# One transformer block with attention, convolution, gated feed-forward and embedding gate

A Trainium2 kernel in Tile, and a series of changes to it. Each change is traced through the code, then its result is given.

The kernel runs one layer over 512 tokens as a single list of weight chunks: `run` loads each chunk on the sync queue, splits it into a high and a low fp32r part in `prep`, and multiplies it on TensorE into the five `mm` banks. A `Group` forms three split products per tile. A `Pair`, used for the 44 pairs of up-projection tiles, forms seven products from four weight quarters, and accumulating DMAs issued from GpSimd build the sums of quarters in place in `raw[2]` and `raw[0]`. Attention, convolution, normalisation and the later part of several evictions run as generators that `pump` advances between chunks, with their tiles in the 75 slots of tag `"a"`. The framework orders accesses to each tile as the code writes them and reuses a slot once its tile's last reader has finished.

## The inputs

The reference program's inputs, by name, type and shape:

~~~text
x: float32 [1, 512, 2048]
p: float32 [1, 1, 512, 256]
g_mix: float32 [1, 2048]
w_in: float32 [1, 2048, 9216]
lam_q1: float32 [1, 64]
lam_k1: float32 [1, 64]
lam_q2: float32 [1, 64]
lam_k2: float32 [1, 64]
g_subln: float32 [1, 128]
w_attn_br: float32 [1, 1024, 2048]
conv_w: float32 [1, 31, 1024]
conv_b: float32 [1, 1024]
ln_g: float32 [1, 1024]
ln_b: float32 [1, 1024]
w_conv_br: float32 [1, 1024, 2048]
w_o: float32 [1, 2048, 2048]
g_ffn: float32 [1, 2048]
w_up: float32 [1, 2048, 11264]
ffn_conv_w: float32 [1, 3, 11264]
ffn_conv_b: float32 [1, 11264]
w_down: float32 [1, 5632, 2048]
g_ple: float32 [1, 2048]
w_ple_gate: float32 [1, 2048, 2048]
w_ple_proj: float32 [1, 256, 2048]
g_final: float32 [2048]
~~~

## The kernel

This version passes the check below.

~~~python
from contextlib import ExitStack
import numpy as np
import concourse.bacc as bacc
import concourse.bass as bass
import concourse.tile as tile
from concourse import mybir
from concourse.bass_utils import run_bass_kernel_spmd
from concourse.masks import make_identity
F32 = mybir.dt.float32
F32R = mybir.dt.float32r
AF = mybir.ActivationFunctionType
ALU = mybir.AluOpType
AX = mybir.AxisListType
P = 128
S = 512
D = 2048
KD = D // P
NH = 8
CC = 1024
KC = CC // P
CK = 31
DFF = 5632
KF = DFF // P
PLE = 256
EPS = 1e-6
LN_EPS = 1e-5
LAM_INIT = 0.8 - 0.6
AHEAD = 16.0
OUTS = [[2 * g, 2 * g + 1, 2 * g + 8, 2 * g + 9] for g in range(4)]
PARTS = [12, 12, 12, 8]
H = S // 2
LEFT, RIGHT = slice(0, H), slice(H, S)
ORDER = [1, 5, 6, 2, 7, 3, 4]
CUTS = [5, 1, 2, 6, 7, 3, 4]
ALL, TOK_A, TOK_B = slice(0, S), slice(0, 256), slice(256, S)
CB = 6
KEPT = 4
WARM = 8
OUT = [2, 4, 4, 4, 2]
SLOTS = 75
RAWS = 7
C_GFFN, C_GPLE, C_GFIN = 0, 16, 32
C_CW = 48
C_CB = C_CW + KC * CK
C_LG = C_CB + KC
C_LB = C_LG + KC
C_FW = C_LB + KC
C_FB = C_FW + 2 * KF * 3
C_GS = C_FB + 2 * KF
C_LAM = C_GS + 1
NPAR = C_LAM + 256
class Group:
    def __init__(self, w, rhs, evict, tok=False, before=None, ns=ALL, keep=None):
        self.ns = ns
        self.w, self.rhs, self.evict, self.tok, self.before = w, rhs, evict, tok, before
        self.n = w.shape[0]
        self.nm = w.shape[3] // P
        self.keep = keep
class Pair:
    n = 7
    def __init__(self, w, rhs, evict, before=None, after=None):
        self.w, self.rhs, self.evict, self.before, self.after = w, rhs, evict, before, after
        self.kh = w.shape[2]
        self.raw, self.cut, self.ps, self.c = {}, {}, {}, {}
class Kernel:
    def __init__(self, tc, ctx, t):
        self.tc, self.nc, self.t = tc, tc.nc, t
        pool = lambda name, bufs, **k: ctx.enter_context(tc.tile_pool(name=name, bufs=bufs, **k))
        self.const = pool("const", 1)
        self.slots = pool("slots", SLOTS)
        self.wraw = pool("wraw", RAWS)
        self.whi = pool("whi", 4)
        self.wlo = pool("wlo", 4)
        self.small = pool("small", 4)
        self.mm = pool("mm", 5, space=bass.MemoryType.PSUM)
        self.aux = pool("aux", 3, space=bass.MemoryType.PSUM)
        self.dram = pool("dram", 1, space=bass.MemoryType.DRAM)
        self.bg = []
    def A(self, dt=F32):
        return self.slots.tile([P, S], dt, tag="a", name="a")
    def X(self):
        return self.aux.tile([P, S], F32, tag="x", name="x")
    def sm(self, n=4, tag="s"):
        return self.small.tile([P, n], F32, tag=tag + str(n), name="sm")
    def D(self, name):
        return self.dram.tile([P, S], F32, tag=name, name=name)
    def load(self, out, in_):
        self.tc.keep_in_program_order(self.nc.sync.dma_start(out=out, in_=in_))
    def add_bg(self, gen, rate=1):
        self.bg.append((gen, rate))
        return gen
    def pump(self):
        for item in list(self.bg):
            gen, rate = item
            for _ in range(rate):
                try:
                    next(gen)
                except StopIteration:
                    self.bg.remove(item)
                    break
    def drain(self, gen):
        for item in list(self.bg):
            if item[0] is gen:
                for _ in gen:
                    pass
                if item in self.bg:
                    self.bg.remove(item)
    def split(self, src, scale=None):
        nc = self.nc
        hi, lo = self.A(F32R), self.A(F32R)
        if scale is None:
            nc.scalar.activation(hi, src, AF.Copy)
            nc.vector.tensor_tensor(lo, src, hi.bitcast(F32), op=ALU.subtract)
        else:
            nc.scalar.activation(hi, src, AF.Copy, scale=scale)
            nc.vector.scalar_tensor_tensor(lo, src, scale, hi.bitcast(F32), op0=ALU.mult, op1=ALU.subtract)
        return hi, lo
    def operands(self, T, q, b1, b2):
        nc = self.nc
        def put(p, src, sign=1.0):
            t = T[p][q] = self.A(F32R)
            if sign == 1.0:
                nc.scalar.activation(t[:, LEFT], src, AF.Copy)
                nc.vector.tensor_tensor(t[:, RIGHT], src, t.bitcast(F32)[:, LEFT], op=ALU.subtract)
            else:
                nc.scalar.activation(t[:, LEFT], src, AF.Copy, scale=sign)
                nc.vector.scalar_tensor_tensor(t[:, RIGHT], src, sign, t.bitcast(F32)[:, LEFT], op0=ALU.mult, op1=ALU.subtract)
        u, v = self.A(), self.A()
        nc.vector.tensor_tensor(u[:, LEFT], b1[:, LEFT], b1[:, RIGHT], op=ALU.subtract)
        nc.vector.tensor_tensor(v[:, LEFT], u[:, LEFT], b2[:, RIGHT], op=ALU.add)
        nc.vector.tensor_tensor(u[:, RIGHT], b2[:, RIGHT], b1[:, RIGHT], op=ALU.subtract)
        nc.vector.tensor_tensor(v[:, RIGHT], v[:, LEFT], b2[:, LEFT], op=ALU.subtract)
        put(1, b1[:, LEFT])
        yield
        put(2, b2[:, LEFT])
        yield
        put(6, v[:, LEFT], -1.0)
        yield
        put(5, u[:, LEFT])
        yield
        put(7, u[:, RIGHT])
        yield
        put(3, b2[:, RIGHT])
        yield
        put(4, v[:, RIGHT])
        yield
    def ones_times(self, parts):
        ps = self.X()
        for n, x in enumerate(parts):
            ins = self.nc.tensor.matmul(ps, lhsT=self.onesr, rhs=x, start=n == 0, stop=n == 1)
            if n == 0:
                self.tc.keep_in_program_order(ins)
        return ps
    def colsum(self, acc):
        nc = self.nc
        parts = self.split(acc)
        yield from self.rest(2)
        ps, d, ss = self.ones_times(parts), self.A(), self.sm()
        for j in range(4):
            nc.vector.tensor_tensor(d[:, j * P:(j + 1) * P], ps[:, j * P:(j + 1) * P], self.ident, op=ALU.mult)
        nc.vector.tensor_reduce(ss, d.rearrange("p (a b) -> p a b", a=4), axis=AX.X, op=ALU.add)
        return ss
    def rest(self, n):
        for _ in range(n):
            yield
    def colsum_now(self, acc, js):
        nc = self.nc
        ps = self.X()
        for n, j in enumerate(js):
            nc.tensor.matmul(ps[:, n:n + 1], lhsT=acc[:, j * P:(j + 1) * P], rhs=self.ones[:, 0:1], start=True, stop=True)
        return ps[:, 0:len(js)]
    def rsqrt(self, ss, scale, eps, n=4):
        nc = self.nc
        v, r, a, r2 = (self.sm(n) for _ in range(4))
        nc.vector.tensor_scalar(v, ss, scale, eps, op0=ALU.mult, op1=ALU.add)
        nc.gpsimd.tensor_tensor(r, v, self.mhalf[:, :n], op=ALU.pow)
        nc.vector.scalar_tensor_tensor(a, v, -0.5, r, op0=ALU.mult, op1=ALU.mult)
        nc.vector.tensor_tensor(a, a, r, op=ALU.mult)
        nc.vector.scalar_tensor_tensor(r2, a, 1.5, r, op0=ALU.add, op1=ALU.mult)
        return r2
    def diag(self, r, n):
        nc = self.nc
        d = self.A()
        for j in range(n):
            nc.vector.tensor_scalar(d[:, j * P:(j + 1) * P], self.ident, r[:, j:j + 1], None, op0=ALU.mult)
        return d
    def bcast(self, r, n=4):
        parts = self.split(self.diag(r, 4))
        yield from self.rest(n)
        b = self.A()
        self.nc.scalar.activation(b, self.ones_times(parts), AF.Copy)
        return b
    def bcast_now(self, r, n):
        d, ps = self.diag(r, n), self.X()
        self.nc.tensor.matmul(ps[:, :n * P], lhsT=self.ones, rhs=d[:, :n * P], start=True, stop=True)
        return ps
    def square_add(self, src, acc):
        nc = self.nc
        if acc is None:
            acc = self.A()
            nc.scalar.activation(acc, src, AF.Square)
        else:
            q = self.A()
            nc.scalar.activation(q, src, AF.Square)
            nc.vector.tensor_tensor(acc, acc, q, op=ALU.add)
        return acc
    def run(self, groups):
        nc = self.nc
        chunks = [(g, c) for g in groups for c in range(g.n)]
        raws, preps, tiles = {}, {}, {}
        begun, new = set(), []
        work = [g.kh * 0.347 if isinstance(g, Pair) else 1.36 * g.nm for g, _ in chunks]
        def cut(hi, lo, w):
            nc.scalar.activation(hi, w, AF.Copy)
            nc.vector.tensor_tensor(lo, w, hi.bitcast(F32), op=ALU.subtract)
        def dma(i, kks=(slice(0, 2),)):
            if i < len(chunks):
                g, c = chunks[i]
                if isinstance(g, Pair):
                    h = {5: 2, 1: 0, 2: 1, 4: 3}.get(CUTS[c])
                    if h is not None:
                        g.raw[h] = self.wraw.tile([P, g.kh, P], F32, tag="w", name="wraw")
                        self.load(out=g.raw[h], in_=g.w[h])
                    return
                if i not in raws:
                    raws[i] = self.wraw.tile([P, 2, S], F32, tag="w", name="wraw")
                for kk in kks:
                    self.load(out=raws[i][:, kk, :g.nm * P], in_=g.w[c][:, kk])
        def loads(i):
            t, j = 0.0, i + 1
            while j < len(chunks) and t < AHEAD and j < i + 7:
                if j not in begun:
                    begun.add(j)
                    new.append(j)
                    dma(j)
                t += work[j]
                j += 1
        def add(g, to, h):
            nc.gpsimd.dma_start(out=g.raw[to], in_=g.w[h], accum_op=ALU.add)
        firsts = []
        def sums():
            while firsts:
                add(firsts.pop(), 2, 3)
            firsts.extend(chunks[j][0] for j in new if isinstance(chunks[j][0], Pair) and chunks[j][1] == 0)
            new.clear()
        def prep(i, kks=(slice(0, 2),)):
            if i >= len(chunks):
                return
            g, c = chunks[i]
            if isinstance(g, Pair):
                hi = self.whi.tile([P, g.kh, P], F32R, tag="w", name="whi")
                lo = self.wlo.tile([P, g.kh, P], F32R, tag="w", name="wlo")
                p = CUTS[c]
                while c == 0 and (firsts or new):
                    sums()
                cut(hi, lo, g.raw[{5: 2, 6: 2, 3: 2, 1: 0, 7: 0, 2: 1, 4: 3}[p]])
                g.cut[p] = hi, lo
                if p in (5, 1, 6):
                    add(g, *{5: (2, 0), 1: (0, 2), 6: (2, 1)}[p])
                return
            raw = raws[i]
            n = g.nm * P
            if g.keep is not None and c < KEPT:
                preps[i] = [self.A(F32R) for _ in range(2)], [self.A(F32R) for _ in range(2)]
                for hi, lo, w in zip(*preps[i], (raw[:, 0], raw[:, 1])):
                    cut(hi, lo, w)
                return
            if i not in preps:
                tiles[i] = (self.whi.tile([P, 2, S], F32R, tag="w", name="whi"),
                            self.wlo.tile([P, 2, S], F32R, tag="w", name="wlo"))
                preps[i] = [[x[:, kk] for kk in range(2)] for x in tiles[i]]
            hi, lo = tiles[i]
            for kk in kks:
                cut(hi[:, kk, :n], lo[:, kk, :n], raw[:, kk, :n])
        loadx = self.start(dma, prep)
        begun.update(range(3))
        cuts = 1
        for i, (g, c) in enumerate(chunks):
            for _ in range(2):
                next(loadx, None)
            sums()
            loads(i)
            while cuts < min(i + (3 if isinstance(g, Pair) else 2), len(chunks) - 1):
                cuts += 1
                prep(cuts)
            raws.pop(i, None)
            tiles.pop(i, None)
            if c == 0 and g.before:
                g.before()
            if isinstance(g, Pair):
                self.pair_step(g, c)
                self.pump()
                continue
            if c == 0:
                g.ps = [self.mm.tile([P, S], F32, tag="m", name="m") for _ in range(g.nm)]
            wh, wl = preps.pop(i)
            if g.keep is not None:
                g.keep.append((wh, wl))
            for kk in range(2):
                k = 2 * c + kk
                st, sp = k == 0, k == 2 * g.n - 1
                for m in range(g.nm):
                    self.products(g, m, k, wh[kk], wl[kk], st, sp)
            if c == g.n - 1:
                g.evict(g.ps)
            self.pump()
        g = self.again
        for m in range(g.nm):
            g.ps[m] = self.mm.tile([P, S], F32, tag="m", name="m")
            for k in range(2 * g.n):
                wh, wl = g.keep[k // 2]
                self.products(g, m, k, wh[k % 2], wl[k % 2], k == 0, k == 2 * g.n - 1)
                if k % 4 == 3:
                    self.pump()
            g.evict(m, g.ps[m])
    def pair_step(self, g, c):
        nc, p = self.nc, ORDER[c]
        name = {1: "b", 6: "b", 7: "b", 4: "b", 2: "a", 5: "c", 3: "c"}[p]
        new = name not in g.ps
        if new:
            g.ps[name] = self.mm.tile([P, S], F32, tag="m", name="m")
        ps = g.ps[name]
        hi, lo = g.cut.pop(p)
        for k in range(g.kh):
            t = g.rhs(p, k)
            nc.tensor.matmul(ps, lhsT=hi[:, k], rhs=t, start=new and k == 0, stop=False, skip_group_check=True)
            nc.tensor.matmul(ps[:, LEFT], lhsT=lo[:, k], rhs=t[:, LEFT], start=False, stop=k == g.kh - 1, skip_group_check=True)
        if p in (1, 6, 5, 4):
            x = g.c[p] = self.A()
            nc.scalar.activation(x, ps, AF.Copy)
        elif p == 2:
            nc.vector.tensor_tensor(g.c[1], ps, g.c[1], op=ALU.add)
        elif p == 7:
            nc.vector.tensor_tensor(g.c[5], ps, g.c[5], op=ALU.add)
        else:
            nc.vector.tensor_tensor(g.c[6], ps, g.c[6], op=ALU.add)
        if p == 4:
            g.evict(g.c[1], g.c[6], g.c[4], g.c[5])
        if g.after:
            g.after(c)
    def products(self, g, m, k, wh, wl, first, last):
        nc = self.nc
        xh, xl = g.rhs(k)
        ms = slice(m * P, (m + 1) * P)
        if g.tok:
            a = ((xh[:, ms], wh), (xh[:, ms], wl), (xl[:, ms], wh))
        else:
            a = ((wh[:, ms], xh[:, g.ns]), (wh[:, ms], xl[:, g.ns]), (wl[:, ms], xh[:, g.ns]))
        out = g.ps[m] if g.tok else g.ps[m][:, :g.ns.stop - g.ns.start]
        for n, (l, r) in enumerate(a):
            nc.tensor.matmul(out, lhsT=l, rhs=r, start=first and n == 0, stop=last and n == 2)
    def start(self, dma, prep):
        nc, t = self.nc, self.t
        gm = self.const.tile([P, KD], F32, name="gm")
        nc.scalar.dma_start(out=gm, in_=t["g_mix"])
        warm = self.const.tile([P, 1], F32, name="warm")
        nc.vector.memset(warm, 0.0)
        nc.scalar.activation(warm, warm, AF.Exp)
        z, ps = self.A(F32R), self.X()
        nc.vector.memset(z.bitcast(F32), 0.0)
        for _ in range(WARM):
            nc.tensor.matmul(ps, lhsT=z[:, :P], rhs=z, start=True, stop=True)
        self.xs, xr = [], []
        def load(k):
            xr.append(self.A())
            self.load(out=xr[k], in_=t["xT"][:, k, :])
            self.xs.append(self.split(xr[k], gm[:, k:k + 1]))
        def rest():
            for k in range(4, KD):
                load(k)
                yield
        for kk in range(2):
            load(kk)
            dma(0, [kk])
            prep(0, [kk])
        for k in range(2, 4):
            load(k)
        for i in range(1, 3):
            dma(i)
            if i < 2:
                prep(i)
        self.ident = self.const.tile([P, P], F32, name="ident")
        make_identity(nc, self.ident)
        self.ones = self.const.tile([P, P], F32, name="ones")
        nc.gpsimd.memset(self.ones, 1.0)
        self.onesr = self.const.tile([P, P], F32R, name="onesr")
        nc.vector.tensor_copy(self.onesr, self.ones)
        self.mhalf = self.const.tile([P, 4], F32, name="mhalf")
        nc.gpsimd.memset(self.mhalf, -0.5)
        self.par = self.const.tile([P, NPAR], F32, name="par")
        def stats():
            acc = None
            for k in range(KD):
                while len(xr) <= k:
                    yield
                if k == 8:
                    self.constants()
                acc = self.square_add(xr[k], acc)
                xr[k] = None
                if k < 6 or k % 2:
                    yield
            ss = yield from self.colsum(acc)
            self.r1 = self.rsqrt(ss, 1.0 / D, EPS)
            self.rb1 = yield from self.bcast(self.r1)
        self.g_stats = self.add_bg(stats())
        return rest()
    def constants(self):
        nc, t = self.nc, self.t
        self.load(out=self.par, in_=t["par"])
        self.dist = self.const.tile([P, S], F32, name="dist")
        nc.gpsimd.iota(self.dist, pattern=[[-1, S]], base=384, channel_multiplier=1, allow_small_or_imprecise_dtypes=True)
        nc.gpsimd.affine_select(out=self.dist, in_=self.dist, pattern=[[-1, S]], compare_op=ALU.is_ge, fill=1e37, base=384, channel_multiplier=1)
        lp, ls = self.const.tile([P, 128], F32, name="lamp"), self.sm(2)
        for c in range(2):
            o = C_LAM + 128 * c
            nc.vector.tensor_tensor(lp[:, 64 * c:64 * c + 64], self.par[:, o:o + 64], self.par[:, o + 64:o + 128], op=ALU.mult)
        nc.vector.tensor_reduce(ls, lp.rearrange("p (a b) -> p a b", a=2), axis=AX.X, op=ALU.add)
        le = self.sm(2)
        nc.scalar.activation(le, ls, AF.Exp)
        self.nlam = self.const.tile([P, 1], F32, name="nlam")
        nc.vector.tensor_tensor(self.nlam, le[:, 1:2], le[:, 0:1], op=ALU.subtract)
        nc.vector.tensor_scalar(self.nlam, self.nlam, -LAM_INIT, None, op0=ALU.add)
        self.gsub = self.const.tile([P, 1], F32, name="gsub")
        nc.vector.tensor_scalar(self.gsub, self.col(C_GS), 1.0 - LAM_INIT, None, op0=ALU.mult)
    def col(self, c):
        return self.par[:, c:c + 1]
    def attention(self):
        nc = self.nc
        units = [(h, i) for h in range(NH) for i in range(4)]
        live = {}
        def scores(h, i):
            q, (kh, kl) = self.q[h], self.k[h]
            w = (i + 1) * P
            if i == 0:
                bias = self.A()
                nc.scalar.activation(bias, self.dist, AF.Copy, scale=-8.0 * 2.0 ** -(h + 1))
                live[h] = bias, self.sm(4, "ss"), self.A()
            bias = live[h][0]
            nm, sums, rc = self.sm(2, "nm"), self.sm(2, "su"), self.sm(2, "rc")
            es = []
            for c in range(2):
                s = self.X()
                n = max(w, 256)
                nc.tensor.matmul(s[:, :n], lhsT=q[c][:, i * P:(i + 1) * P], rhs=kh[c][:, :n], start=True, stop=False)
                nc.tensor.matmul(s[:, :n], lhsT=q[c][:, i * P:(i + 1) * P], rhs=kl[c][:, :n], start=False, stop=True)
                e = self.A()
                nc.vector.tensor_tensor_reduce(out=e[:, :w], in0=s[:, :w], in1=bias[:, 384 - i * P:S], scale=-0.125, scalar=3.0e38,
                                               op0=ALU.add, op1=ALU.min, accum_out=nm[:, c:c + 1])
                nc.scalar.activation(e[:, :w], e[:, :w], AF.Exp, scale=-1.0, bias=nm[:, c:c + 1], accum_out=sums[:, c:c + 1])
                es.append(e)
            nc.vector.reciprocal(rc, sums)
            nc.vector.tensor_tensor(rc[:, 1:2], rc[:, 1:2], self.nlam, op=ALU.mult)
            nc.vector.tensor_scalar(es[0][:, :w], es[0][:, :w], rc[:, 0:1], None, op0=ALU.mult)
            nc.vector.scalar_tensor_tensor(es[0][:, :w], es[1][:, :w], rc[:, 1:2], es[0][:, :w], op0=ALU.mult, op1=ALU.add)
            live[h, i] = es[0]
        def transposes(h, i):
            a = live.pop((h, i))
            w = (i + 1) * P
            ps, at = self.X(), self.A()
            for b in range(i + 1):
                nc.tensor.transpose(out=ps[:, b * P:(b + 1) * P], in_=a[:, b * P:(b + 1) * P], identity=self.ident)
            nc.scalar.activation(at[:, :w], ps[:, :w], AF.Copy)
            live[h, i] = at
        def values(h, i):
            at = live.pop((h, i))
            ps = self.X()
            hv = slice((h % 4) * P, (h % 4 + 1) * P)
            for b in range(i + 1):
                nc.tensor.matmul(ps[:, :P], lhsT=at[:, b * P:(b + 1) * P], rhs=self.v[h // 4][b][:, hv], start=b == 0, stop=b == i)
            _, ss, o = live[h]
            oi = o[:, i * P:(i + 1) * P]
            nc.scalar.activation(oi, ps[:, :P], AF.Copy)
            sq = self.small.tile([P, P], F32, tag="sq", name="sq")
            nc.scalar.activation(sq, oi, AF.Square, accum_out=ss[:, i:i + 1])
        def finish(h):
            _, ss, o = live.pop(h)
            r = self.rsqrt(ss, 1.0 / P, EPS)
            for i in range(4):
                oi = o[:, i * P:(i + 1) * P]
                nc.vector.tensor_scalar(oi, oi, r[:, i:i + 1], None, op0=ALU.mult)
            yield
            ps, of = self.X(), self.A()
            for i in range(4):
                nc.tensor.transpose(out=ps[:, i * P:(i + 1) * P], in_=o[:, i * P:(i + 1) * P], identity=self.ident)
            nc.scalar.activation(of, ps, AF.Copy, scale=self.gsub)
            self.os[h] = self.split(of)
        fin = []
        n = step = 0
        pend = []
        while n < len(units) or pend or fin:
            for f in list(fin):
                try:
                    next(f)
                except StopIteration:
                    fin.remove(f)
            for p in list(pend):
                age = step - p[0]
                if age == 2:
                    transposes(*p[1])
                if age == 4:
                    values(*p[1])
                    pend.remove(p)
                    if p[1][1] == 3:
                        fin.append(finish(p[1][0]))
            if n < len(units) and units[n][0] in self.q:
                scores(*units[n])
                pend.append((step, units[n]))
                n += 1
            step += 1
            yield
    def conv(self):
        nc = self.nc
        ys = []
        for ct in range(KC):
            while ct not in self.us:
                yield
            u, y = self.us.pop(ct), self.A()
            w = C_CW + ct * CK
            nc.scalar.activation(y, u, AF.Identity, scale=self.col(w + CK - 1), bias=self.col(C_CB + ct))
            for k in range(CK - 2, -1, -1):
                s = CK - 1 - k
                nc.vector.scalar_tensor_tensor(y[:, s:], u[:, :S - s], self.col(w + k), y[:, s:], op0=ALU.mult, op1=ALU.add)
                yield
            ys.append(y)
        acc = self.A()
        nc.vector.tensor_tensor(acc, ys[0], ys[1], op=ALU.add)
        for y in ys[2:]:
            nc.vector.tensor_tensor(acc, acc, y, op=ALU.add)
            yield
        ss = yield from self.colsum(acc)
        mu = self.sm()
        nc.vector.tensor_scalar(mu, ss, 1.0 / CC, None, op0=ALU.mult)
        mb = yield from self.bcast(mu, CB)
        yield
        acc = None
        for y in ys:
            nc.vector.tensor_tensor(y, y, mb, op=ALU.subtract)
            acc = self.square_add(y, acc)
            yield
            yield
        ss = yield from self.colsum(acc)
        rb = yield from self.bcast(self.rsqrt(ss, 1.0 / CC, LN_EPS), CB)
        yield
        for ct, y in enumerate(ys):
            nc.vector.scalar_tensor_tensor(y, y, self.col(C_LG + ct), rb, op0=ALU.mult, op1=ALU.mult)
            sg = self.A()
            nc.scalar.activation(sg, y, AF.Sigmoid, bias=self.col(C_LB + ct))
            nc.vector.scalar_tensor_tensor(y, y, self.col(C_LB + ct), sg, op0=ALU.add, op1=ALU.mult)
            yield
            yield
            self.cs[ct] = self.split(y)
            yield
            yield
    def build(self):
        nc, t = self.nc, self.t
        wi = t["w_in"]
        groups = []
        self.q, self.k, self.v = {}, {}, {}
        self.os, self.us, self.cs = {}, {}, {}
        rhs_x = lambda k: self.xs[k]
        def ev_v(half):
            def f(ps):
                vs = [self.A() for _ in ps]
                if half == 0:
                    for v, p in zip(vs, ps):
                        nc.scalar.activation(v, p, AF.Copy)
                else:
                    scale_v(vs, ps)
                self.v[half] = vs
            return f
        def scale_v(vs, src):
            for tb in range(4):
                nc.vector.tensor_scalar(vs[tb], src[tb], self.r1[:, tb:tb + 1], None, op0=ALU.mult)
        def scaled(ps, rb):
            a = self.A()
            nc.vector.tensor_tensor(a, ps, rb, op=ALU.mult)
            return a
        def ev_qk(h0):
            def f(ps):
                if h0 == 0:
                    self.drain(self.g_stats)
                    scale_v(self.v[0], self.v[0])
                z = [scaled(p, self.rb1) for p in ps]
                self.add_bg(heads(h0, z))
            return f
        def heads(h0, z):
            top, bot = slice(0, 64), slice(64, P)
            parts = []
            for j in range(2):
                q, k = z[j], z[2 + j]
                sq, kh, kl = ([self.A(F32R) for _ in range(2)] for _ in range(3))
                ql = self.A(F32R)
                for c, r in enumerate((top, bot)):
                    nc.scalar.activation(sq[c][r], q[r], AF.Copy)
                    nc.vector.tensor_tensor(ql[r], q[r], sq[c].bitcast(F32)[r], op=ALU.subtract)
                    nc.scalar.activation(kh[c][r], k[r], AF.Copy)
                    nc.vector.tensor_tensor(kl[c][r], k[r], kh[c].bitcast(F32)[r], op=ALU.subtract)
                parts.append((sq, kh, kl, ql))
                yield
            yield
            for sq, kh, kl, ql in parts:
                for c, (r, o) in enumerate(((top, bot), (bot, top))):
                    for dst, src in ((sq[c], ql), (kh[c], kh[c]), (kl[c], kl[c])):
                        self.load(out=dst.bitcast(F32)[o], in_=src.bitcast(F32)[r])
            yield
            yield
            for j, (sq, kh, kl, ql) in enumerate(parts):
                self.k[h0 + j] = kh, kl
                self.q[h0 + j] = sq
        order = [("v", 0), ("qk", 0), ("qk", 2), ("v", 1), ("qk", 4), ("qk", 6)]
        for gi, (kind, a) in enumerate(order):
            if kind == "v":
                groups.append(Group(wi[gi], rhs_x, ev_v(a), tok=True))
            else:
                groups.append(Group(wi[gi], rhs_x, ev_qk(a)))
        def ev_glu(i):
            def f(ps):
                z = [scaled(p, self.rb1) for p in (ps[2], ps[3], ps[0], ps[1])]
                for j in range(2):
                    nc.scalar.activation(z[j], z[j], AF.Sigmoid)
                    nc.vector.tensor_tensor(z[2 + j], z[2 + j], z[j], op=ALU.mult)
                    self.us[2 * i + j] = z[2 + j]
            return f
        for i in range(4):
            groups.append(Group(wi[6 + i], rhs_x, ev_glu(i)))
        ga, gc = {}, {}
        def ev_gate(dst, mg):
            def f(ps):
                for m in range(4):
                    z = scaled(ps[m], self.rb1)
                    nc.scalar.activation(z, z, AF.Sigmoid)
                    dst[4 * mg + m] = z
            return f
        def ev_attn(mg):
            def f(ps):
                for m in range(4):
                    z = ga[4 * mg + m]
                    nc.vector.tensor_tensor(z, ps[m], z, op=ALU.mult)
            return f
        ms = {}
        def ev_conv(mg):
            def chain(zs):
                for m, z in zs:
                    nc.vector.tensor_tensor(z, z, ga.pop(m), op=ALU.add)
                    ms[m] = self.split(z)
                    yield
            def f(ps):
                zs = []
                for m in range(4):
                    z = gc.pop(4 * mg + m)
                    nc.vector.tensor_tensor(z, ps[m], z, op=ALU.mult)
                    zs.append((4 * mg + m, z))
                self.chain(chain(zs))
            return f
        self.chains = []
        for mg in range(4):
            groups.append(Group(wi[10 + mg], rhs_x, ev_gate(ga, mg)))
        for mg in range(4):
            groups.append(Group(t["w_attn"][mg], lambda k: self.os[k], ev_attn(mg),
                                before=(lambda: self.drain(self.g_attn)) if mg == 0 else None))
        for mg in range(4):
            groups.append(Group(wi[14 + mg], rhs_x, ev_gate(gc, mg)))
        def before_conv():
            self.drain(self.g_conv)
            self.xs = None
        for mg in range(4):
            groups.append(Group(t["w_conv"][mg], lambda k: self.cs[k], ev_conv(mg), before=before_conv if mg == 0 else None))
        x1d, T2 = {}, {p: {} for p in ORDER}
        self.x1 = {}
        xr = {}
        later = []
        def load_res(mg):
            def f():
                if mg == 0:
                    self.finish_chains()
                for m in OUTS[mg]:
                    xr[m] = self.A()
                    self.load(out=xr[m], in_=t["xT"][:, m, :])
                if mg == 3:
                    load_p()
            return f
        def ev_res(mg):
            def chain():
                h = {}
                for m in OUTS[mg]:
                    self.nacc = self.square_add(xr[m], self.nacc)
                    h[m] = self.A()
                    nc.scalar.activation(h[m], xr[m], AF.Copy, scale=self.col(C_GFFN + m))
                    x1d[m] = self.D(f"x1d{m}")
                    self.load(out=x1d[m], in_=xr[m])
                    yield
                for q in OUTS[mg][:2]:
                    ops = self.operands(T2, q, h[q], h[q + 8])
                    if mg < 2:
                        yield from ops
                    else:
                        later.append(ops)
            def f(ps):
                for m, p in zip(OUTS[mg], ps):
                    nc.vector.tensor_tensor(xr[m], p, xr[m], op=ALU.add)
                self.chain(chain())
            return f
        def scales():
            yield from stats("rb2")()
            self.nrb2 = self.A()
            nc.scalar.activation(self.nrb2, self.rb2, AF.Copy, scale=-1.0)
        self.nacc = None
        def stats(name):
            def f():
                ss = yield from self.colsum(self.nacc)
                self.nacc = None
                b = yield from self.bcast(self.rsqrt(ss, 1.0 / D, EPS))
                setattr(self, name, b)
            return f
        for mg in range(4):
            groups.append(Group(t["w_o"][mg], lambda k: ms[k], ev_res(mg), before=load_res(mg)))
        ps_, pjd = [], {}
        def load_p():
            for k in range(2):
                a = self.A()
                self.load(out=a, in_=t["pT"][:, k, :])
                ps_.append(self.split(a))
        def ev_proj(mg):
            def f(ps):
                if mg == 0:
                    self.finish_chains()
                    self.chain(scales())
                for m in range(4):
                    z = self.A()
                    if m % 2:
                        nc.scalar.activation(z, ps[m], AF.Copy)
                    else:
                        nc.vector.tensor_copy(z, ps[m])
                    pjd[4 * mg + m] = self.D(f"pjd{4 * mg + m}")
                    self.load(out=pjd[4 * mg + m], in_=z)
                for ops in later:
                    next(ops, None)
                    next(ops, None)
            return f
        for mg in range(4):
            groups.append(Group(t["w_proj"][mg], lambda k: ps_[k], ev_proj(mg)))
        hid = {}
        def fold(c, eng):
            eng.tensor_tensor(c[:, LEFT], c[:, LEFT], c[:, RIGHT], op=ALU.add)
        def first_up():
            for ops in later:
                for _ in ops:
                    pass
        def ev_up(j):
            def chain(c11, c12, c21, c22):
                ys = []
                for l, r, rb, ch in ((c11, c12, self.rb2, j), (c21, c22, self.nrb2, KF + j)):
                    u, y = self.A(), self.A()
                    nc.vector.tensor_tensor(u[:, LEFT], l[:, LEFT], l[:, RIGHT], op=ALU.add)
                    nc.vector.tensor_tensor(u[:, RIGHT], r[:, LEFT], r[:, RIGHT], op=ALU.add)
                    nc.vector.tensor_tensor(u, u, rb, op=ALU.mult)
                    yield
                    w = C_FW + 3 * ch
                    nc.scalar.activation(y, u, AF.Identity, scale=self.col(w + 2), bias=self.col(C_FB + ch))
                    for s in (1, 2):
                        nc.vector.scalar_tensor_tensor(y[:, s:], u[:, :S - s], self.col(w + 2 - s), y[:, s:], op0=ALU.mult, op1=ALU.add)
                    ys.append(y)
                    yield
                yg, yv = ys
                nc.scalar.activation(yg, yg, AF.Silu)
                nc.vector.tensor_tensor(yg, yg, yv, op=ALU.mult)
                hid[j] = self.D(f"hid{j}")
                self.load(out=hid[j], in_=yg)
                yield
            def f(*c):
                self.finish_chains()
                self.chain(chain(*c))
            return f
        F0 = [sum(PARTS[:i]) for i in range(len(PARTS))]
        hs = {}
        def fetch(pi):
            raw = {}
            for f in range(F0[pi], F0[pi] + PARTS[pi] + 2):
                if f < F0[pi] + PARTS[pi]:
                    raw[f] = self.A()
                    self.load(out=raw[f], in_=hid[f])
                if f - 2 >= F0[pi]:
                    hs[f - 2] = self.split(raw.pop(f - 2))
                yield
        for j in range(KF):
            groups.append(Pair(t["w_up"][j], lambda p, k: T2[p][k], ev_up(j), before=first_up if j == 0 else None))
        builders = {}
        def ready(pi, mg):
            def f():
                if mg == 0:
                    if pi == 0:
                        self.finish_chains()
                        builders[0] = fetch(0)
                    for _ in builders[pi]:
                        pass
                if pi == 0:
                    for m in range(4 * mg, 4 * mg + 4):
                        self.x1[m] = self.A()
                        self.load(out=self.x1[m], in_=x1d[m])
                if mg == 1 and pi + 1 < len(PARTS):
                    builders[pi + 1] = self.add_bg(fetch(pi + 1))
            return f
        def ev_down(mg):
            def f(ps):
                for m in range(4):
                    z = self.x1[4 * mg + m]
                    nc.vector.tensor_tensor(z, ps[m], z, op=ALU.add)
            return f
        for pi, n in enumerate(PARTS):
            for mg in range(4):
                groups.append(Group(t["w_down"][mg][F0[pi] // 2:(F0[pi] + n) // 2], lambda k, pi=pi: hs[F0[pi] + k],
                                    ev_down(mg), before=ready(pi, mg)))
        h2, pj = {}, {}
        def split_x1():
            for k in range(KD):
                h2[k] = self.split(self.x1[k], self.col(C_GPLE + k))
                self.nacc = self.square_add(self.x1[k], self.nacc)
                if k % 2:
                    yield
            yield from stats("rb3")()
        def begin_gate():
            self.g_split = self.add_bg(split_x1())
            next(self.g_split)
            next(self.g_split)
        def load_pj(mg):
            def f():
                if mg == 0:
                    begin_gate()
                for m in range(4 * mg, 4 * mg + 4):
                    pj[m] = self.A()
                    self.load(out=pj[m], in_=pjd[m])
            return f
        def ev_gate2(m0, ns=ALL):
            def chain(zs):
                for m, z in zs:
                    z = z[:, ns]
                    x = self.x1[m][:, ns]
                    nc.scalar.activation(z, z, AF.Sigmoid)
                    nc.vector.tensor_tensor(z, z, pj[m][:, ns], op=ALU.mult)
                    nc.vector.tensor_tensor(z, z, x, op=ALU.add)
                    if m == 0:
                        self.nacc = self.A()
                        nc.scalar.activation(self.nacc, z, AF.Square)
                    else:
                        q = self.A()[:, ns]
                        nc.scalar.activation(q, z, AF.Square)
                        nc.vector.tensor_tensor(self.nacc[:, ns], self.nacc[:, ns], q, op=ALU.add)
                    nc.scalar.activation(x, z, AF.Copy, scale=self.col(C_GFIN + m))
                    yield
                if m == KD - 1:
                    yield from final(ns)
            def f(ps):
                if m0 == 0:
                    self.drain(self.g_split)
                zs = []
                for m, p in enumerate(ps):
                    z = self.A()
                    nc.vector.tensor_tensor(z[:, ns], p[:, :ns.stop - ns.start], self.rb3[:, ns], op=ALU.mult)
                    zs.append((m0 + m, z))
                self.chain(chain(zs))
            return f
        def final(ns):
            js = range(ns.start // P, ns.stop // P)
            n = ns.stop - ns.start
            r = self.rsqrt(self.colsum_now(self.nacc, js), 1.0 / D, EPS, len(js))
            rb = self.bcast_now(r, len(js))
            yield
            m = 0
            for w in OUT:
                o = self.wraw.tile([P, 4, 256], F32, tag="w", name="o")
                for x in range(w):
                    nc.vector.tensor_tensor(o[:, x], rb[:, :n], self.x1[m + x][:, ns], op=ALU.mult)
                nc.sync.dma_start(out=t["out"][m:m + w, :, ns].rearrange("m p n -> p m n"), in_=o[:, :w])
                m += w
                yield
        kept = []
        for mg in range(4):
            groups.append(Group(t["w_gate"][mg], lambda k: h2[k], ev_gate2(4 * mg, TOK_A if mg == 3 else ALL),
                                ns=TOK_A if mg == 3 else ALL, keep=kept if mg == 3 else None, before=load_pj(mg)))
        self.again = Group(t["w_gate"][3], lambda k: h2[k], lambda m, ps: ev_gate2(12 + m, TOK_B)([ps]), ns=TOK_B, keep=kept)
        self.again.ps = {}
        self.g_attn = self.add_bg(self.attention())
        self.g_conv = self.add_bg(self.conv(), 3)
        self.run(groups)
        self.finish_chains()
    def chain(self, gen):
        self.chains.append(self.add_bg(gen, 2))
    def finish_chains(self):
        for c in self.chains:
            self.drain(c)
        self.chains = []
def _chunks(w):
    k, m = w.shape
    return np.ascontiguousarray(w.reshape(k // 256, 2, P, m // S, S).transpose(3, 0, 2, 1, 4))
def _cols(v):
    return v.reshape(-1, v.shape[-1] // P, P).transpose(2, 1, 0).reshape(P, -1)
def kernel(x, p, g_mix, w_in, lam_q1, lam_k1, lam_q2, lam_k2, g_subln, w_attn_br, conv_w, conv_b, ln_g, ln_b, w_conv_br,
           w_o, g_ffn, w_up, ffn_conv_w, ffn_conv_b, w_down, g_ple, w_ple_gate, w_ple_proj, g_final):
    wi = w_in[0]
    q, k, v, glu, gates = wi[:, :1024], wi[:, 1024:2048], wi[:, 2048:3072], wi[:, 3072:5120], wi[:, 5120:]
    cols = []
    for kind, a in (("v", 0), ("qk", 0), ("qk", 2), ("v", 512), ("qk", 4), ("qk", 6)):
        if kind == "v":
            cols.append(v[:, a:a + 512])
        else:
            cols += [q[:, a * P:(a + 2) * P], k[:, a * P:(a + 2) * P]]
    for i in range(4):
        cols += [glu[:, 256 * i:256 * i + 256], glu[:, 1024 + 256 * i:1024 + 256 * i + 256]]
    cols.append(gates)
    o_cols = np.concatenate([np.arange(P * m, P * m + P) for g in OUTS for m in g])
    up = w_up[0].reshape(2, KD // 2, P, 2, KF, P).transpose(4, 3, 0, 2, 1, 5).reshape(KF, 4, P, KD // 2, P)
    lam = np.concatenate([lam_q1[0], lam_k1[0], lam_q2[0], lam_k2[0]])
    par = np.concatenate([_cols(g_ffn[0]), _cols(g_ple[0]), _cols(g_final), _cols(conv_w[0]), _cols(conv_b[0]),
                          _cols(ln_g[0]), _cols(ln_b[0]), _cols(ffn_conv_w[0]), _cols(ffn_conv_b[0]), _cols(g_subln[0]),
                          np.broadcast_to(lam, (P, 256))], axis=1)
    arrays = {
        "xT": x[0].T.reshape(KD, P, S).transpose(1, 0, 2),
        "pT": p[0, 0].T.reshape(PLE // P, P, S).transpose(1, 0, 2),
        "g_mix": _cols(g_mix[0]),
        "par": par,
        "w_in": _chunks(np.concatenate(cols, axis=1)),
        "w_attn": _chunks(w_attn_br[0]),
        "w_conv": _chunks(w_conv_br[0]),
        "w_o": _chunks(w_o[0][:, o_cols]),
        "w_up": up,
        "w_down": _chunks(w_down[0]),
        "w_gate": _chunks(w_ple_gate[0]),
        "w_proj": _chunks(w_ple_proj[0]),
    }
    arrays = {n: np.ascontiguousarray(a) for n, a in arrays.items()}
    nc = bacc.Bacc("TRN2", target_bir_lowering=False, num_devices=1, dynamic_dma_scratch_size=2048)
    t = {n: nc.dram_tensor(n, a.shape, F32, kind="ExternalInput").ap() for n, a in arrays.items()}
    t["out"] = nc.dram_tensor("out", (KD, P, S), F32, kind="ExternalOutput").ap()
    with tile.TileContext(nc) as tc, ExitStack() as ctx:
        Kernel(tc, ctx, t).build()
    r = run_bass_kernel_spmd(nc, [arrays], core_ids=[0])
    o = r.results[0]["out"]
    return np.ascontiguousarray(o.reshape(D, S).T).reshape(1, S, D)
~~~

## The check

Each version is built for the chip and then run in the instruction-level simulator with its race detector on. The run must end, and the outputs must be finite and agree with the reference within bounds. A version can fail by a data race (a PSUM bank conflict among them), a semaphore race, a deadlock, NaN or inf, wrong values, a read of memory that it has not written, or a refusal by the build. The simulator fills memory that was never written with NaN and refuses most reads of bytes that still belong to an earlier tile. Tile gives a tile its slot at its first write; tiles of one tag take their slots in the order in which the code first writes them, while other ready work may be reordered; a deadlock over slots is found when the kernel is built.

## Change 1, to the kernel above

~~~diff
--- before.py
+++ after.py
@@ -34,7 +34,7 @@
 CUTS = [5, 1, 2, 6, 7, 3, 4]
 ALL, TOK_A, TOK_B = slice(0, S), slice(0, 256), slice(256, S)
 CB = 6
-KEPT = 4
+KEPT = 5
 WARM = 8
 OUT = [2, 4, 4, 4, 2]
 SLOTS = 75
@@ -239,9 +239,9 @@
             nc.gpsimd.dma_start(out=g.raw[to], in_=g.w[h], accum_op=ALU.add)
         firsts = []
         def sums():
-            while firsts:
-                add(firsts.pop(), 2, 3)
-            firsts.extend(chunks[j][0] for j in new if isinstance(chunks[j][0], Pair) and chunks[j][1] == 0)
+            for g in firsts:
+                add(g, 2, 3)
+            firsts[:] = [chunks[j][0] for j in new if isinstance(chunks[j][0], Pair) and chunks[j][1] == 0]
             new.clear()
         def prep(i, kks=(slice(0, 2),)):
             if i >= len(chunks):
@@ -278,11 +278,11 @@
         for i, (g, c) in enumerate(chunks):
             for _ in range(2):
                 next(loadx, None)
-            sums()
             loads(i)
             while cuts < min(i + (3 if isinstance(g, Pair) else 2), len(chunks) - 1):
                 cuts += 1
                 prep(cuts)
+            sums()
             raws.pop(i, None)
             tiles.pop(i, None)
             if c == 0 and g.before:
~~~

The change raises `KEPT` from 4 to 5, makes `sums()` iterate over `firsts` and then replace its contents, and moves the main loop's `sums()` call after the `prep` calls. Two things are to be checked: whether each `Pair` has `w[3]` added into `raw[2]` exactly once before its first cut, and whether the 75 slots of tag `"a"` cover every tile live together in the gate groups.

`loads` appends each chunk to `new` once, guarded by `begun`. Let f be a pair's first chunk. Between pairs a chunk's work is 8 × 0.347 = 2.776, so `AHEAD` reaches f at iteration f-6. That iteration's `sums()` moves the pair to `firsts`, f-5 issues `add(g, 2, 3)`, and the cut comes at f-3. The first pair, behind `w_proj` chunks of 5.44, is begun at f-3; `prep` at f-2 finds it in `firsts` and adds before cutting. The slice assignment drops each added pair, so every add happens once.

When the last gate group evicts, tag `"a"` holds 16 `x1`, 32 `h2`, `rb3`, `nacc`, four `pj` and 5 × 4 kept tiles: 74. The first `z` takes slot 75; the second finds none. The first is freed only after its Square into `q`, first written after all four `z`. The 74 wait for `self.again`. Its first two outputs and three unread `g.ps` fill `mm`, so its third waits on `z`, closing the circle.

Verdict: it deadlocks.

Result: the version deadlocked.

~~~text
DeadlockException: Deadlock detected!
Tile a_21947 (needed by I-21948, InstTensorTensor from kernel.py::858) is waiting for a slot of tag 'a' (without tag= or offset=, a tile's tag is its name) of pool 'slots' (bufs=75); all of that tag's slots are held by a_17690, a_17692, a_17694, a_17696, a_17886, a_17888, a_17890, a_17892, a_18110, a_18112, a_18114, a_18116, a_18342, a_18344, a_18346, a_18348, a_20682, a_20683, a_20688, a_20689, a_20695, a_20696, a_20702, a_20703, a_20745, a_20746, a_20752, a_20753, a_20789, a_20790, a_20796, a_20797, a_20833, a_20834, a_20840, a_20841, a_20877, a_20878, a_20884, a_20885, a_20921, a_20922, a_2 [cut]
[cut]
~~~

## Change 2, to the kernel above

~~~diff
--- before.py
+++ after.py
@@ -34,7 +34,7 @@
 CUTS = [5, 1, 2, 6, 7, 3, 4]
 ALL, TOK_A, TOK_B = slice(0, S), slice(0, 256), slice(256, S)
 CB = 6
-KEPT = 4
+KEPT = 5
 WARM = 8
 OUT = [2, 4, 4, 4, 2]
 SLOTS = 75
@@ -239,9 +239,9 @@
             nc.gpsimd.dma_start(out=g.raw[to], in_=g.w[h], accum_op=ALU.add)
         firsts = []
         def sums():
-            while firsts:
-                add(firsts.pop(), 2, 3)
-            firsts.extend(chunks[j][0] for j in new if isinstance(chunks[j][0], Pair) and chunks[j][1] == 0)
+            for g in firsts:
+                add(g, 2, 3)
+            firsts[:] = [chunks[j][0] for j in new if isinstance(chunks[j][0], Pair) and chunks[j][1] == 0]
             new.clear()
         def prep(i, kks=(slice(0, 2),)):
             if i >= len(chunks):
@@ -251,8 +251,6 @@
                 hi = self.whi.tile([P, g.kh, P], F32R, tag="w", name="whi")
                 lo = self.wlo.tile([P, g.kh, P], F32R, tag="w", name="wlo")
                 p = CUTS[c]
-                while c == 0 and (firsts or new):
-                    sums()
                 cut(hi, lo, g.raw[{5: 2, 6: 2, 3: 2, 1: 0, 7: 0, 2: 1, 4: 3}[p]])
                 g.cut[p] = hi, lo
                 if p in (5, 1, 6):
@@ -278,11 +276,11 @@
         for i, (g, c) in enumerate(chunks):
             for _ in range(2):
                 next(loadx, None)
-            sums()
             loads(i)
             while cuts < min(i + (3 if isinstance(g, Pair) else 2), len(chunks) - 1):
                 cuts += 1
                 prep(cuts)
+            sums()
             raws.pop(i, None)
             tiles.pop(i, None)
             if c == 0 and g.before:
~~~

The change raises `KEPT` to 5, makes `sums()` replace the contents of `firsts`, removes the `sums()` loop from `prep`, and calls `sums()` after the `prep` calls. Two things are to be checked: whether the 75 `slots` buffers suffice for the kept weights beside the other live tiles, and whether every `Pair` has `w[3]` added into `raw[2]` before `prep` cuts it for `p == 5`.

`prep` gives each kept chunk four tiles from `self.A(F32R)`, so `KEPT = 5` holds 20. When the last gate group evicts, 16 `x1`, 32 `h2`, `rb3`, `nacc` and `pj[12]` to `pj[15]` are live too: 74 of 75, all still read by the `self.again` pass or after it. `z` for m = 12 takes the last slot and `z` for m = 13 waits. The former is released only after its Square into `q`, and `q` is first written after all four `z`. In `mm`, three buffers wait to be read into the missing `z` and two hold `self.again` outputs, so its third m cannot start and the kept tiles stay. The build deadlocks.

The first pair's first chunk f enters `new` at iteration f-3, and that iteration's `sums()`, which follows `prep`, moves the pair to `firsts`. At f-2 `prep` cuts `raw[2]` for `p == 5` with only `w[2]` in it; `w[3]` is added after. That second fault shows only in computed values, and the slot deadlock is met first, during the build.

Verdict: it deadlocks.

Result: the version deadlocked.

~~~text
DeadlockException: Deadlock detected!
Tile a_21947 (needed by I-21948, InstTensorTensor from kernel.py::856) is waiting for a slot of tag 'a' (without tag= or offset=, a tile's tag is its name) of pool 'slots' (bufs=75); all of that tag's slots are held by a_17690, a_17692, a_17694, a_17696, a_17886, a_17888, a_17890, a_17892, a_18110, a_18112, a_18114, a_18116, a_18342, a_18344, a_18346, a_18348, a_20682, a_20683, a_20688, a_20689, a_20695, a_20696, a_20702, a_20703, a_20745, a_20746, a_20752, a_20753, a_20789, a_20790, a_20796, a_20797, a_20833, a_20834, a_20840, a_20841, a_20877, a_20878, a_20884, a_20885, a_20921, a_20922, a_2 [cut]
[cut]
~~~

## Change 3, to the kernel above

~~~diff
--- before.py
+++ after.py
@@ -34,7 +34,7 @@
 CUTS = [5, 1, 2, 6, 7, 3, 4]
 ALL, TOK_A, TOK_B = slice(0, S), slice(0, 256), slice(256, S)
 CB = 6
-KEPT = 4
+KEPT = 5
 WARM = 8
 OUT = [2, 4, 4, 4, 2]
 SLOTS = 75
@@ -239,9 +239,9 @@
             nc.gpsimd.dma_start(out=g.raw[to], in_=g.w[h], accum_op=ALU.add)
         firsts = []
         def sums():
-            while firsts:
-                add(firsts.pop(), 2, 3)
-            firsts.extend(chunks[j][0] for j in new if isinstance(chunks[j][0], Pair) and chunks[j][1] == 0)
+            for g in firsts:
+                add(g, 2, 3)
+            firsts[:] = [chunks[j][0] for j in new if isinstance(chunks[j][0], Pair) and chunks[j][1] == 0]
             new.clear()
         def prep(i, kks=(slice(0, 2),)):
             if i >= len(chunks):
@@ -278,7 +278,6 @@
         for i, (g, c) in enumerate(chunks):
             for _ in range(2):
                 next(loadx, None)
-            sums()
             loads(i)
             while cuts < min(i + (3 if isinstance(g, Pair) else 2), len(chunks) - 1):
                 cuts += 1
~~~

The change raises `KEPT` to 5, makes `sums()` replace the contents of `firsts`, and drops the main loop's `sums()` call, leaving only the one in `prep`. Two things are to be checked: whether the loop in `prep` adds `w[3]` into each `raw[2]` exactly once before its cut, and whether the tiles of tag `"a"` live during the last gate group and its second pass fit in `SLOTS`.

`loads` still appends to `new`, and now only `prep` at `c == 0` empties it. Let f be a pair's first chunk. It is begun at iteration f-6 and cut at f-3; for the first pair, behind the `w_proj` groups, at f-3 and f-2. When `prep(f)` enters the loop, `firsts` is empty and `new` holds f. The first `sums()` moves the pair to `firsts`, the second issues `add(g, 2, 3)` and leaves both lists empty. The next pair's first chunk, f+7, is begun only at f+1. Each pair gets one add, before its cut.

In the last gate group five kept chunks hold 5 × 4 = 20 tiles. With 16 `x1`, 32 `h2`, `rb3`, `nacc` and four `pj` that is 74. The first `z` takes slot 75 and the second has none. The first cannot go before its Square writes `q`, which comes after all four `z`. The 74 need `self.again` to finish, but its first two outputs and three unread `g.ps` fill the five `mm` buffers. Each waits for the other.

Verdict: it deadlocks.

Result: the version deadlocked.

~~~text
DeadlockException: Deadlock detected!
Tile a_21947 (needed by I-21948, InstTensorTensor from kernel.py::857) is waiting for a slot of tag 'a' (without tag= or offset=, a tile's tag is its name) of pool 'slots' (bufs=75); all of that tag's slots are held by a_17690, a_17692, a_17694, a_17696, a_17886, a_17888, a_17890, a_17892, a_18110, a_18112, a_18114, a_18116, a_18342, a_18344, a_18346, a_18348, a_20682, a_20683, a_20688, a_20689, a_20695, a_20696, a_20702, a_20703, a_20745, a_20746, a_20752, a_20753, a_20789, a_20790, a_20796, a_20797, a_20833, a_20834, a_20840, a_20841, a_20877, a_20878, a_20884, a_20885, a_20921, a_20922, a_2 [cut]
[cut]
~~~

## Change 4, to the kernel above

~~~diff
--- before.py
+++ after.py
@@ -251,8 +251,6 @@
                 hi = self.whi.tile([P, g.kh, P], F32R, tag="w", name="whi")
                 lo = self.wlo.tile([P, g.kh, P], F32R, tag="w", name="wlo")
                 p = CUTS[c]
-                while c == 0 and (firsts or new):
-                    sums()
                 cut(hi, lo, g.raw[{5: 2, 6: 2, 3: 2, 1: 0, 7: 0, 2: 1, 4: 3}[p]])
                 g.cut[p] = hi, lo
                 if p in (5, 1, 6):
~~~

The change removes the loop in `prep` that calls `sums()` until `firsts` and `new` are empty, leaving the main loop's call as the only one. Two things are to be checked: whether every `Pair` passes through `new` and `firsts` to `add(g, 2, 3)` before its `p == 5` cut, and whether `raw[2]` holds the sums that the cuts for 6 and 3 need.

A pair's first chunk f enters `new` in `loads`; the next iteration's `sums()` moves the pair to `firsts`, and the one after issues the add of `w[3]`. Between pairs a chunk's work is 8 × 0.347 = 2.776, so `AHEAD = 16.0` begins f at iteration f-6, the add falls at f-4, and `prep(f)` runs at f-3: 43 pairs are in order. Before the first pair stand `w_proj` chunks of 1.36 × 4 = 5.44, and `AHEAD` reaches f only at f-3. It is moved at f-2 and added at f-1, yet a `Group` prepares two ahead, so `prep(f)` cuts at f-2. That cut for `p == 5` reads `raw[2]` holding `w[2]` alone.

After that cut `w[0]` is added, and `w[3]` at f-1. The cut for 6, written at iteration f, sees all three quarters, and `w[1]` then completes 3. Product 5 alone is short. It enters `g.c[5]` and `g.c[6]`, which fill `u[:, RIGHT]`, so `hid[0]` is wrong for tokens 256 to 511 and `w_down` carries that to the output.

Verdict: it gives wrong values.

Result: the version gave wrong values.

~~~text
output 0 (1, 512, 2048): relative error 1.205e-01 (under 2e-2 is asked for); farthest at (0, 493, 2046): -0.3907581865787506 for 109.23880767822266
~~~

## Change 5, to the kernel above

~~~diff
--- before.py
+++ after.py
@@ -239,9 +239,9 @@
             nc.gpsimd.dma_start(out=g.raw[to], in_=g.w[h], accum_op=ALU.add)
         firsts = []
         def sums():
-            while firsts:
-                add(firsts.pop(), 2, 3)
-            firsts.extend(chunks[j][0] for j in new if isinstance(chunks[j][0], Pair) and chunks[j][1] == 0)
+            for g in firsts:
+                add(g, 2, 3)
+            firsts[:] = [chunks[j][0] for j in new if isinstance(chunks[j][0], Pair) and chunks[j][1] == 0]
             new.clear()
         def prep(i, kks=(slice(0, 2),)):
             if i >= len(chunks):
~~~

The change makes `sums()` iterate over `firsts` without popping and then replace its contents through a slice assignment, where it popped each entry and extended the list. Two things are to be checked: whether each `Pair` has `w[3]` added into `raw[2]` exactly once before its first cut, and whether the `while c == 0 and (firsts or new)` loop in `prep` ends with both lists empty.

`begun` lets `loads` append each chunk to `new` once. A pair's first chunk f enters at iteration f-6; `sums()` at f-5 puts the pair in `firsts`, and `sums()` at f-4 iterates over it, issues `add(g, 2, 3)` and overwrites the list. `prep(f)` cuts at f-3. The first pair is begun at f-3, since `w_proj` chunks weigh 5.44 each, and is moved at f-2; the loop in `prep` adds it in that same iteration, before the cut. Nothing changes `firsts` during the iteration, and the assignment removes every pair just added, so each add happens once. The slice assignment alters the enclosing list in place, and `g` in the `for` is local to `sums`, so the main loop's `g` is untouched.

In the `while` loop nothing appends to `new`. One call clears `new` and leaves in `firsts` only pairs that came from it; a second call adds those and assigns an empty list. The loop ends after at most two calls with both lists empty, and the same adds reach `raw[2]`.

Verdict: it passes the check.

Result: the version passed the check.

## Change 6, to the kernel above

~~~diff
--- before.py
+++ after.py
@@ -217,8 +217,7 @@
             if i < len(chunks):
                 g, c = chunks[i]
                 if isinstance(g, Pair):
-                    h = {5: 2, 1: 0, 2: 1, 4: 3}.get(CUTS[c])
-                    if h is not None:
+                    for h in {0: (0,), 1: (1,), 2: (2, 3)}.get(c, ()):
                         g.raw[h] = self.wraw.tile([P, g.kh, P], F32, tag="w", name="wraw")
                         self.load(out=g.raw[h], in_=g.w[h])
                     return
@@ -231,7 +230,6 @@
             while j < len(chunks) and t < AHEAD and j < i + 7:
                 if j not in begun:
                     begun.add(j)
-                    new.append(j)
                     dma(j)
                 t += work[j]
                 j += 1
~~~

The change loads a pair's quarters 0 and 1 at its first two chunks and quarters 2 and 3 at its third, and removes `new.append(j)` from `loads`. Two things are to be checked: whether the seven `wraw` buffers serve the new load order without a circular wait, and whether `g.raw[2]` holds `w[2]` plus `w[3]` when `prep` cuts it for `p == 5`.

A pair now takes `wraw` buffers for quarters 0, 1, 2, 3, the last two at `c == 2`. From the second pair on, that chunk is begun six iterations ahead, at chunk 3 of the preceding pair, when `prep` has already passed that pair's chunk 5. Quarter 1 was last cut at chunk 2, quarter 0 at chunk 4 and quarter 2 at chunk 5, so only the old quarter 3 awaits a later cut: 4 + 1 tiles against seven buffers. Every load waits only for cuts written before it, and there is no circle.

`new.append(j)` was the only line that filled `new`, and `firsts` is filled only from `new`. Both stay empty, the loop in `prep` never runs its body, and `add(firsts.pop(), 2, 3)` is never reached. The cut for 5 sees `w[2]`, the cut for 6 sees `w[2]` + `w[0]`, the cut for 3 adds `w[1]`; `w[3]` is missing from all three. In all 44 pairs these products enter `g.c[4]`, `g.c[5]` and `g.c[6]`, three of the four blocks that `ev_up` receives, so the output is finite but wrong.

Verdict: it gives wrong values.

Result: the version gave wrong values.

~~~text
output 0 (1, 512, 2048): relative error 5.856e-01 (under 2e-2 is asked for); farthest at (0, 159, 280): -164.8621368408203 for 42.92867660522461
~~~
